# A change to a kernel

A Trainium2 kernel in Tile for eight cores. Each change is traced through the code before it is run; then its result is given, and at the end why.

## The inputs

From the reference program:

~~~python
D_MODEL = 2048
BATCH = 1
SEQ = 256
DEPTH = 1
GRID_W = 64
CTX_LEN = 256
GLA_HEADS = 8
GLA_DK = 64
GLA_DV = 128
GLA_RANK = 16
GLA_TAU = 16.0
GLA_CHUNK = 64
DIFF_HEADS = 8
DIFF_DQK = 64
DIFF_DV = 128
D_FF = 5632
CONV_W = 3
Q_BLOCK = 128
ROPE_THETA = 10000.0
EPS = 1e-6
GLA_QK = GLA_HEADS * GLA_DK
GLA_V = GLA_HEADS * GLA_DV
DIFF_QK = DIFF_HEADS * 2 * DIFF_DQK
DIFF_V = DIFF_HEADS * DIFF_DV
IN_SIZES = [GLA_QK, GLA_QK, GLA_V, GLA_V, GLA_RANK, GLA_RANK, DIFF_QK, DIFF_QK, DIFF_V]
D_IN = sum(IN_SIZES)
IN_OFFSETS = [int(v) for v in np.cumsum(IN_SIZES)[:-1]]
kernel_name = "hybrid_gla_diffattn_convffn_dit_block"
~~~

The reference program's inputs, by name, type and shape, before any split over the cores:

~~~text
x: bfloat16 [1, 256, 2048]
c: bfloat16 [1, 2048]
ctx: bfloat16 [1, 256, 2048]
c_ctx: bfloat16 [2048]
w_ada: bfloat16 [1, 2048, 12288]
b_ada: bfloat16 [1, 12288]
norm1_w: bfloat16 [1, 2048]
w_in: bfloat16 [1, 2048, 6176]
w_a_up_f: bfloat16 [1, 16, 512]
b_a_f: bfloat16 [1, 512]
w_a_up_b: bfloat16 [1, 16, 512]
b_a_b: bfloat16 [1, 512]
gla_onorm_w: bfloat16 [1, 128]
diff_qnorm_w: bfloat16 [1, 64]
diff_knorm_w: bfloat16 [1, 64]
lambda_q1: bfloat16 [1, 64]
lambda_k1: bfloat16 [1, 64]
lambda_q2: bfloat16 [1, 64]
lambda_k2: bfloat16 [1, 64]
diff_onorm_w: bfloat16 [1, 128]
w_proj_gla: bfloat16 [1, 1024, 2048]
w_proj_diff: bfloat16 [1, 1024, 2048]
w_gate: bfloat16 [1, 2048, 4096]
b_gate: bfloat16 [1, 4096]
w_out: bfloat16 [1, 2048, 2048]
norm2_w: bfloat16 [1, 2048]
w_up: bfloat16 [1, 2048, 11264]
conv_w: bfloat16 [1, 3, 11264]
conv_b: bfloat16 [1, 11264]
w_down: bfloat16 [1, 5632, 2048]
~~~

## The kernel

This version passes the check below.

~~~python
import math
import numpy as np
import concourse.bass as bass
from concourse import mybir
bf = mybir.dt.bfloat16
f32 = mybir.dt.float32
f16 = mybir.dt.float16
AF = mybir.ActivationFunctionType
OP = mybir.AluOpType
AX = mybir.AxisListType
EPS = 1e-6
D = 2048
LN8 = math.log(0.125)
UP, WG, WP, WO, WIA, WIB, XT, LO, HX, HC, ADA, QK = 0, 45056, 61440, 69632, 77824, 94208, 103424, 119808, 136192, 144448, 152704, 169088
U2 = 32768
def input_shard_spec():
    return {}
def _consts():
    import ml_dtypes
    bfl = ml_dtypes.bfloat16
    ident = np.eye(128, dtype=np.float32)
    rot = np.zeros((128, 128), np.float32)
    for m in range(128):
        if m % 32 < 16:
            rot[m + 16, m] = -1.0
        else:
            rot[m - 16, m] = 1.0
    inv = 10000.0 ** (-np.arange(16, dtype=np.float64) / 16)
    pos = np.arange(256)
    ang = np.zeros((128, 256))
    for p in range(128):
        d = p % 64
        t = (pos // 64) if d < 32 else (pos % 64)
        ang[p] = t * inv[d % 16]
    cf = np.concatenate([rot, np.cos(ang), np.sin(ang)], axis=1).astype(np.float16)
    blk = np.zeros((128, 128), np.float32)
    blk[:64, :64] = 1
    blk[64:, 64:] = 1
    msk = np.zeros((128, 8, 128), np.float32)
    i = np.arange(128)
    for n, m in enumerate([64, 32, 16, 8, 4, 2, 1]):
        msk[:, n, :] = (i[:, None] // (2 * m) == i[None, :] // (2 * m))
    msk[:, 7, :] = 0.25 * np.eye(128)
    cb = np.concatenate([ident, blk, msk.reshape(128, 1024)], axis=1).astype(bfl)
    return cf, cb
def kernel(tc, ins, outs):
    nc = tc.nc
    G = [list(range(8))]
    pid = nc.partition_id()
    V, S, P, T = nc.vector, nc.scalar, nc.gpsimd, nc.tensor
    cf_np, cb_np = _consts()
    cf_d = nc.inline_tensor(cf_np, name="cst_f16")
    cb_d = nc.inline_tensor(cb_np, name="cst_bf16")
    from contextlib import ExitStack
    es = ExitStack()
    big = es.enter_context(tc.sbuf_pool(name="big", bufs=1))
    psp = es.enter_context(tc.psum_pool(name="ps", bufs=1))
    sm = es.enter_context(tc.sbuf_pool(name="sm", bufs=1))
    def B(name, shape, dt, off):
        return big.tile(shape, dt, name=name, offset=off)
    def t(name, shape, dt):
        return sm.tile(shape, dt, name=name)
    NB = {"p": 2, "a": 2, "g": 2, "t": 1, "f": 1}
    def ps(name, shape, dt=f32, tag="a"):
        return psp.tile(shape, dt, name=name, tag=tag, bufs=NB[tag])
    def act(out, in_, func, **kw):
        S.activation(out, in_, func, **kw)
    def inv1p(out, in_):
        act(out, in_, AF.Ln, bias=1.0)
        act(out, out, AF.Exp, scale=-1.0)
    def rms_(out, in_, n):
        act(out, in_, AF.Ln, scale=1.0 / n, bias=epsT[0:in_.shape[0], :])
        return S.activation(out, out, AF.Exp, scale=-0.5)
    S.preload_act_table_set("natural_log_exp_and_others")
    dq_ = nc.sync
    wdep = mybir.DependencyInfo(mybir.DependencyClass.Sync, mybir.DependencyReason.DATA)
    ndep = mybir.DependencyInfo(mybir.DependencyClass.NoSync, mybir.DependencyReason.DATA)
    chain = []
    def order_after(inst, prev):
        tc.add_manual_dep(inst.ins, prev.ins.name, ndep, reason="issue order on one engine")
    def wload(out, in_, win=3, after=None):
        i_ = dq_.dma_start(out=out, in_=in_).ins
        if after is not None:
            tc.add_manual_dep(i_, after.name, wdep, reason="keep the queues free for an exchange")
        elif len(chain) >= win:
            tc.add_manual_dep(i_, chain[-win].name, wdep, reason="bound the number of weight loads in flight")
        chain.append(i_)
    xs = B("xs", [64, D], bf, HX)
    dq_.dma_start(out=xs[0:32, :], in_=ins["ctx"][0, bass.ds(pid * 32, 32), :])
    dq_.dma_start(out=xs[32:64, :], in_=ins["x"][0, bass.ds(pid * 32, 32), :])
    identb_t = t("identb", [128, 256], bf)
    S.dma_start(out=identb_t[:], in_=cb_d[:, 0:256])
    identb, blkb = identb_t[:, 0:128], identb_t[:, 128:256]
    svc = t("svc", [32, 128], bf)
    S.dma_start(out=svc[0:16, :], in_=ins["c"][0, :].rearrange("(r q) -> r q", q=128))
    S.dma_start(out=svc[16:32, :], in_=ins["c_ctx"][:].rearrange("(r q) -> r q", q=128))
    sv0 = t("sv0", [16, 128], bf)
    S.dma_start(out=sv0[0:12, :], in_=ins["b_ada"][0].rearrange("(j m) -> j m", j=6)[:, bass.ds(pid * 256, 256)].rearrange("j (r q) -> j r q", q=128))
    S.dma_start(out=sv0[12:14, :], in_=ins["norm1_w"][0, bass.ds(pid * 256, 256)].rearrange("(r q) -> r q", q=128))
    for rr, nm in ((14, "diff_knorm_w"), (15, "diff_qnorm_w")):
        P.dma_start(out=sv0[rr:rr + 1, :].rearrange("p (a b) -> p a b", a=2), in_=ins[nm][0:1, :].unsqueeze(1).to_broadcast([1, 2, 64]))
    epsT = t("epsT", [128, 1], f32)
    P.memset(epsT[:], EPS)
    onesb_t = t("onesb", [128, 128], bf)
    P.memset(onesb_t[:], 1.0)
    onesf_t = t("onesf", [128, 128], f32)
    P.memset(onesf_t[:], 1.0)
    onesb, onesf = onesb_t[:], onesf_t[:]
    wadav = ins["w_ada"][0].rearrange("(k p) n -> p k n", p=128)
    ada0 = B("ada0", [128, 16, 2, 256], bf, ADA)
    for kq in range(2):
        for j in range(2):
            wload(ada0[:, kq * 8:kq * 8 + 8, j, :], wadav[:, kq * 8:kq * 8 + 8, bass.ds(j * 2048 + pid * 256, 256)], win=4)
    winv = ins["w_in"][0].rearrange("(k p) n -> p k n", p=128)
    wiB = B("wiB", [128, 16, 288], bf, WIB)
    wiA = B("wiA", [128, 16, 512], bf, WIA)
    cb = t("cb", [128, 1024], bf)
    cf = t("cf", [128, 128 + 512], f16)
    def load_wa(j, base):
        for hk in range(2):
            wload(wiA[:, hk * 8:hk * 8 + 8, j * 128:j * 128 + 128], winv[:, hk * 8:hk * 8 + 8, bass.ds(base + pid * 128, 128)])
    wload(wiA[:, 0:8, 128:256], winv[:, 0:8, bass.ds(3104 + 1024 + pid * 128, 128)], win=8)
    sv = t("sv", [128, 128], bf)
    V.memset(sv[:], 0.0)
    sv2 = t("sv2", [128, 128], bf)
    V.memset(sv2[:], 0.0)
    R_BADA, R_N1, R_N2, R_BG, R_BA, R_GON, R_DON, R_QN, R_KN = 0, 12, 14, 16, 20, 21, 22, 15, 14
    R_CB, R_CW, R_CBT, R_CWT = 0, 10, 40, 41
    cps = ps("cps", [128, 32], bf, tag="t")
    T.transpose(cps[:, 0:32], svc[:], identb[0:32, 0:32])
    cT = t("cT", [128, 32], f32)
    ce = t("ce", [128, 32], f32)
    V.tensor_copy(out=cT[:], in_=cps[:])
    cea = S.activation(ce[:], cT[:], AF.Exp, scale=-1.0)
    V.tensor_scalar(ce[:], ce[:], 1.0, None, OP.add)
    V.reciprocal(ce[:], ce[:])
    V.tensor_mul(cT[:, 0:32], cT[:, 0:32], ce[:])
    c4 = t("c4", [128, 16, 4], bf)
    for i in range(2):
        V.tensor_copy(out=c4[:, :, 2 * i], in_=cT[:, 16 * i:16 * i + 16])
        c4i = V.tensor_sub(c4[:, :, 2 * i + 1], cT[:, 16 * i:16 * i + 16], c4[:, :, 2 * i])
    sqj = B("sqj", [64, D], bf, HX + 4096)
    ssx = t("ssx", [64, 1], f32)
    act(sqj[:], xs[:], AF.Square, accum_out=ssx[:])
    rst = t("rst", [64, 1], f32)
    order_after(cea, rms_(rst[:], ssx[:], D))
    dgr = t("dgr", [64, 64], f16)
    V.tensor_scalar(dgr[:], identb[0:64, 0:64], rst[:], None, OP.mult)
    xTm = B("xTm", [128, 2, 16, 32], f16, HC + 1024)
    xtp = [ps("xtp", [128, 8, 64]) for i in range(2)]
    for k in range(16):
        xtl = T.matmul(xtp[k // 8][:, k % 8, :], lhsT=xs[:, k * 128:k * 128 + 128], rhs=dgr[:], start=True, stop=True)
    for i in range(2):
        (V.tensor_copy if i == 0 else S.copy)(out=xTm[:, 1, i * 8:i * 8 + 8, :], in_=xtp[i][:, :, 32:64])
    for i in range(2):
        xtc_ = (V.tensor_copy if i == 0 else S.copy)(out=xTm[:, 0, i * 8:i * 8 + 8, :], in_=xtp[i][:, :, 0:32])
        if i == 0:
            xtc = xtc_
    xT = [B(f"xT{i}", [128, 8, 16, 32], f16, XT + 8192 * i) for i in range(2)]
    AB = t("AB", [128, 8, 2, 2, 2], f32)
    cps0 = ps("cps0", [128, 16], bf, tag="f")
    order_after(T.transpose(cps0[:], sv0[:], identb[0:16, 0:16]), xtl)
    svt0_ = t("svt0", [128, 16], f32)
    svt0 = svt0_[:]
    order_after(V.tensor_copy(out=svt0, in_=cps0[:]), xtc)
    nb0 = t("nb0", [128, 2], f32)
    V.tensor_scalar(nb0[:], svt0[:, 2:4], 1.0, None, OP.add)
    ev, mms = [], []
    def ada_mm(w, cols, n, name, tag="t"):
        p_ = ps(name, [128, 2, n], tag=tag)
        for h in range(2):
            for k in range(16):
                mms.append(T.matmul(p_[:, h, :], lhsT=w[:, k, h * 128:h * 128 + 128], rhs=c4[:, k, cols], start=(k == 0), stop=(k == 15)))
        return ada_ev(p_, n, name)
    def ada_ev(p_, n, name):
        s_ = t(name + "s", [128, 2, n], f32)
        if n == 2:
            i_ = V.tensor_copy(out=s_[:], in_=p_[:])
            order_after(i_, mgi)
        else:
            for h in range(2):
                i_ = V.tensor_copy(out=s_[:, h, :], in_=p_[h][:])
        ev.append(i_.ins)
        return s_
    a0p = [[ps(f"a0_{j}", [128, 4], tag="p"), ps(f"a0_{j}", [128, 4], tag="tf"[j])] for j in range(2)]
    for kq in range(2):
        for j in range(2):
            for h in range(2):
                for k in range(kq * 8, kq * 8 + 8):
                    mms.append(T.matmul(a0p[j][h][:], lhsT=ada0[:, k, j, h * 128:h * 128 + 128], rhs=c4[:, k, :], start=(k == 0), stop=(k == 15)))
    ABm = t("ABm", [128, 2, 2, 2], f32)
    for j in range(2):
        s_ = ada_ev(a0p[j], 4, f"a0_{j}")
        s4 = s_[:].rearrange("p h (c l) -> p c h l", l=2)
        o_ = ABm[:, 1 - j, :, :]
        V.tensor_add(o_, s4[:, :, :, 0], s4[:, :, :, 1])
        V.tensor_add(o_, o_, (nb0[:] if j == 1 else svt0[:, 0:2]).unsqueeze(1).to_broadcast([128, 2, 2]))
    abm = V.tensor_mul(ABm[:, 0, :, :], ABm[:, 0, :, :], svt0[:, 12:14].unsqueeze(1).to_broadcast([128, 2, 2]))
    wload(wiA[:, 8:16, 128:256], winv[:, 8:16, bass.ds(3104 + 1024 + pid * 128, 128)], after=abm.ins)
    wload(wiB[:, :, 64:128], winv[:, :, bass.ds(512 + pid * 64, 64)], after=abm.ins)
    wload(wiB[:, :, 128:160], winv[:, :, 3072:3104], after=abm.ins)
    with tc.collective(replica_groups=G, shared_outs=[xT[1][:], AB[:]], sems=2) as c:
        sx, sab = c.sems
        ix = c.remote_dma_broadcast_einops(xT[1][:].rearrange("p r k t -> p r (k t)"), xTm[:, 1, :, :].rearrange("p k t -> p (k t)"), remote_sem=sx, repeat="R p f -> S p R f")
        iab = c.remote_dma_broadcast_einops(AB[:].rearrange("p r a c h -> p r (a c h)"), ABm[:].rearrange("p a c h -> p (a c h)"), remote_sem=sab, repeat="R p f -> S p R f")
        c.wait_inc(sx, ix, acquire=[xT[1][:]])
        c.wait_inc(sab, iab, acquire=[AB[:]])
    with tc.collective(replica_groups=G, shared_outs=[xT[0][:]], sems=1) as c:
        (sc_,) = c.sems
        ic = c.remote_dma_broadcast_einops(xT[0][:].rearrange("p r k t -> p r (k t)"), xTm[:, 0, :, :].rearrange("p k t -> p (k t)"), remote_sem=sc_, repeat="R p f -> S p R f")
        c.wait_inc(sc_, ic, acquire=[xT[0][:]])
    msk = cb[:]
    dq_.dma_start(out=cf[:], in_=cf_d[:, :])
    q = dq_
    q.dma_start(out=sv[R_N2:R_N2 + 2, :], in_=ins["norm2_w"][0, bass.ds(pid * 256, 256)].rearrange("(r q) -> r q", q=128))
    q.dma_start(out=sv[R_BG:R_BG + 4, :], in_=ins["b_gate"][0].rearrange("(j m) -> j m", j=2)[:, bass.ds(pid * 256, 256)].rearrange("j (r q) -> j r q", q=128))
    for i, nm in enumerate(("b_a_f", "b_a_b")):
        q.dma_start(out=sv[R_BA:R_BA + 1, 64 * i:64 * i + 64], in_=ins[nm][0:1, bass.ds(pid * 64, 64)])
    for rr, nm in ((R_GON, "gla_onorm_w"), (R_DON, "diff_onorm_w")):
        q.dma_start(out=sv[rr:rr + 1, :], in_=ins[nm][0:1, :])
    Wa = t("Wa", [128, 128], bf)
    V.memset(Wa[:], 0.0)
    q.dma_start(out=Wa[64:80, 0:64], in_=ins["w_a_up_f"][0, :, bass.ds(pid * 64, 64)])
    q.dma_start(out=Wa[80:96, 64:128], in_=ins["w_a_up_b"][0, :, bass.ds(pid * 64, 64)])
    load_wa(0, 3104)
    wload(wiB[:, :, 0:64], winv[:, :, bass.ds(pid * 64, 64)])
    load_wa(3, 1024)
    load_wa(2, 3104 + 2048)
    dq_.dma_start(out=cb[:], in_=cb_d[:, 256:1280])
    rotf, cosT, sinT = cf[:, 0:128], cf[:, 128:384], cf[:, 384:640]
    wload(wiB[:, :, 160:288], winv[:, :, bass.ds(2048 + pid * 128, 128)])
    lamb = t("lamb", [128, 4, 64], bf)
    for i, nm in enumerate(("lambda_q1", "lambda_q2", "lambda_k1", "lambda_k2")):
        q.dma_start(out=lamb[:, i, :], in_=ins[nm][0, :].partition_broadcast(128))
    adaj = {}
    def load_ada(j, off, after=None):
        adaj[j] = B(f"ada{j}", [128, 16, 256], bf, off)
        for hk in range(2):
            wload(adaj[j][:, hk * 8:hk * 8 + 8, :], wadav[:, hk * 8:hk * 8 + 8, bass.ds(j * 2048 + pid * 256, 256)], after=after)
    load_ada(2, ADA)
    load_ada(4, ADA + 8192)
    wg = B("wg", [128, 16, 512], bf, WG)
    wgv = ins["w_gate"][0].rearrange("(k p) n -> p k n", p=128)
    for g in range(2):
        for hk in range(2):
            wload(wg[:, hk * 8:hk * 8 + 8, g * 256:g * 256 + 256], wgv[:, hk * 8:hk * 8 + 8, bass.ds(g * 2048 + pid * 256, 256)])
    xo = t("xo", [128, 2, 256], bf)
    dq_.dma_start(out=xo[:], in_=ins["x"][0].rearrange("(a p) n -> p a n", p=128)[:, :, bass.ds(pid * 256, 256)])
    wp = B("wp", [128, 2, 8, 256], bf, WP)
    for i, nm in enumerate(("w_proj_gla", "w_proj_diff")):
        wload(wp[:, i, :, :], ins[nm][0].rearrange("(k p) n -> p k n", p=128)[:, :, bass.ds(pid * 256, 256)])
    qt = B("qt", [128, 8, 256], bf, QK)
    kt = B("kt", [128, 8, 256], bf, QK + 4096)
    P.memset(qt[:], 0.0)
    P.memset(kt[:], 0.0)
    def warm(n, prev, rhs):
        w_ = ps("warm", [128, 512], tag="f")
        for _ in range(n):
            i_ = T.matmul(w_[:], lhsT=identb, rhs=rhs, start=True, stop=True)
            order_after(i_, prev)
            prev = i_
        return prev
    warm(8, mms[-1], qt[:, 0:2, :].rearrange("p a b -> p (a b)"))
    hx = B("hx", [128, 16, 256], f16, HX)
    hc = B("hc", [128, 16, 256], f16, HC)
    last_hi = None
    for ci, h_ in ((0, hx), (1, hc)):
        for k in range(16):
            a_ = AB[:, k // 2, 0, ci, k % 2:k % 2 + 1]
            b_ = AB[:, k // 2, 1, ci, k % 2:k % 2 + 1]
            o_ = h_[:, k, :].rearrange("p (r t) -> p r t", t=32)
            i_ = xT[1 - ci][:, :, k, :]
            if k % 3 != 2 and k % 5 != 4:
                last_hi = V.tensor_scalar(o_, i_, a_, b_, OP.mult, OP.add)
            elif k % 3 != 2:
                P.tensor_scalar(o_, i_, a_, b_, OP.mult, OP.add)
            else:
                act(o_, i_, AF.Identity, scale=a_, bias=b_)
        if ci == 0:
            first_hi = last_hi
    def group(name, w, c0, m, ci, tag="p"):
        p_ = ps(name, [128, 256], tag=tag)
        h_ = (hx, hc)[ci]
        for k in range(16):
            i_ = T.matmul(p_[0:m, :], lhsT=w[:, k, c0:c0 + m], rhs=h_[:, k, :], start=(k == 0), stop=(k == 15))
        gmm.append(i_)
        return p_
    gmm = []
    kr = B("kr", [128, 512], f16, LO)
    qr = B("qr", [128, 256], f16, LO + 1024)
    def qk_norm(n, p_, wcol, out):
        sq = B(f"sq{n}", [128, 256], bf, LO + 1536 + 512 * n)
        act(sq[:], p_[:], AF.Square)
        sp = ps("nsp", [128, 256], tag="f")
        T.matmul(sp[:], lhsT=blkb, rhs=sq[:], start=True, stop=True)
        rq = B(f"rq{n}", [128, 256], f32, LO + 3072 + 1024 * n)
        rms_(rq[:], sp[:], 64)
        V.scalar_tensor_tensor(out=out, in0=p_[:], scalar=svt0[:, wcol:wcol + 1], in1=rq[:], op0=OP.mult, op1=OP.mult)
    def rope(n, src, out):
        rp_ = ps("rotp", [128, 256], tag="f")
        T.matmul(rp_[:], lhsT=rotf, rhs=src, start=True, stop=True)
        t1 = B(f"t1{n}", [128, 256], f32, LO + 6144 + 1024 * n)
        t2 = B(f"t2{n}", [128, 256], f32, LO + 8192 + 1024 * n)
        (P if n == 0 else V).tensor_tensor(out=t1[:], in0=src, in1=cosT, op=OP.mult)
        V.tensor_tensor(out=t2[:], in0=rp_[:], in1=sinT, op=OP.mult)
        V.tensor_add(out, t1[:], t2[:])
    p_dk = group("dk", wiA, 128, 128, 0, "a")
    svp = ps("svp", [128, 128], bf, tag="t")
    order_after(T.transpose(svp[:], sv[:], identb), gmm[-1])
    svt = t("svt", [128, 128], f32)
    order_after(V.tensor_copy(out=svt[:], in_=svp[:]), first_hi)
    dw = t("dw", [128, 1], f32)
    V.tensor_scalar(dw[:], svt[:, R_DON:R_DON + 1], 0.8, None, OP.mult)
    kn = B("kn", [128, 256], f16, LO + 10240)
    qn = B("qn", [128, 256], f16, LO + 10752)
    qk_norm(0, p_dk, R_KN, kn[:])
    rope(0, kn[:], kr[:, 256:512])
    p_k = group("gk", wiB, 64, 96, 0)
    gaT = B("gaT", [128, 2, 256], bf, U2 + 11264)
    S.copy(out=gaT[64:96, 1, :], in_=p_k[64:96, :])
    K2 = B("K2", [128, 256], bf, U2 + 10752)
    V.tensor_copy(out=K2[0:64, :], in_=p_k[0:64, :])
    S.copy(out=K2[64:128, ::-1], in_=p_k[0:64, :])
    p_dkc = group("dkc", wiA, 128, 128, 1, "a")
    qk_norm(2, p_dkc, R_KN, kr[:, 0:256])
    p_kc = group("gkc", wiB, 64, 96, 1)
    S.copy(out=gaT[64:96, 0, :], in_=p_kc[64:96, :])
    K2c = t("K2c", [128, 256], bf)
    V.tensor_copy(out=K2c[0:64, :], in_=p_kc[0:64, :])
    S.copy(out=K2c[64:128, :], in_=p_kc[0:64, :])
    zp = ps("zp", [128, 2, 256], tag="g")
    for g in (1, 0):
        T.matmul(zp[0:64, g, :], lhsT=Wa[64:96, 0:64], rhs=gaT[64:96, g, :], start=True, stop=True)
        T.matmul(zp[64:128, g, :], lhsT=Wa[64:96, 64:128], rhs=gaT[64:96, g, ::-1], start=True, stop=True)
    p_dq = group("dq", wiA, 0, 128, 0, "a")
    qk_norm(1, p_dq, R_QN, qn[:])
    rope(1, qn[:], qr[:])
    p_q = group("gq", wiB, 0, 64, 0)
    Q2 = B("Q2", [128, 256], bf, U2 + 10240)
    V.tensor_copy(out=Q2[0:64, :], in_=p_q[0:64, :])
    S.copy(out=Q2[64:128, ::-1], in_=p_q[0:64, :])
    ba = svt[:, R_BA:R_BA + 1]
    az = B("az", [128, 2, 256], f32, 32768)
    mz = B("mz", [128, 2, 256], f32, 34816)
    beta = t("beta", [128, 2, 256], f32)
    act(az[:], zp[:], AF.Abs, bias=ba)
    V.tensor_scalar(mz[:], zp[:], ba, 0.0, OP.add, OP.min)
    act(az[:], az[:], AF.Exp, scale=-1.0)
    act(az[:], az[:], AF.Ln, bias=1.0)
    for g in (0, 1):
        V.tensor_tensor_scan(beta[:, g, :], mz[:, g, :], az[:, g, :], 0.0, OP.add, OP.subtract)
    bc, bx = beta[:, 0, :], beta[:, 1, :]
    bend = t("bend", [128, 1], f32)
    V.tensor_scalar(bend[:], bc[:, 255:256], 1.0 / 16, None, OP.mult)
    Fc = t("Fc", [128, 256], bf)
    act(Fc[0:64, :], bc[0:64, :], AF.Exp, scale=-1.0 / 16, bias=bend[0:64, :])
    act(Fc[64:128, ::-1], bc[64:128, :], AF.Exp, scale=-1.0 / 16, bias=bend[64:128, :])
    kcT = t("kcT", [128, 256], bf)
    V.tensor_mul(kcT[:], K2c[:], Fc[:])
    kcp = ps("kcp", [128, 2, 128], bf, tag="t")
    for i in range(2):
        T.transpose(kcp[:, i, :], kcT[:, i * 128:i * 128 + 128], identb)
    kcs = t("kcs", [128, 2, 128], bf)
    V.tensor_copy(out=kcs[:], in_=kcp[:])
    lnc = t("lnc", [128, 1], f32)
    V.memset(lnc[:], LN8)
    E0 = t("E0", [128, 256], bf)
    act(E0[:], bx, AF.Exp, scale=1.0 / 16, bias=lnc[:])
    qxp = t("qxp", [128, 256], bf)
    V.tensor_mul(qxp[0:64, :], Q2[0:64, :], E0[0:64, :])
    V.tensor_mul(qxp[64:128, ::-1], Q2[64:128, :], E0[64:128, :])
    Dl = B("Dl", [128, 8, 2, 128], f32, 103424)
    Fl = B("Fl", [128, 2, 8, 128], bf, 111616)
    for l in range(8):
        m = 128 >> l
        nb = 256 // (2 * m)
        src = bx.rearrange("p (n h m) -> p n h m", h=2, m=m)
        dst = Dl[:, l, :, :].rearrange("p h (n m) -> p n h m", m=m)
        for h in range(2):
            (V if l < 4 else P).tensor_tensor(out=dst[:, :, h, :], in0=src[:, :, h, :], in1=src[:, :, 1, 0:1].to_broadcast([128, nb, m]), op=OP.subtract)
    act(Fl[:, 0, :, :], Dl[:, :, 0, :], AF.Exp, scale=-1.0 / 16)
    act(Fl[:, 1, :, :], Dl[:, :, 1, :], AF.Exp, scale=1.0 / 16, bias=lnc[:])
    for l in range(8):
        m = 128 >> l
        def vw(a, h):
            return a.rearrange("p (n h m) -> p n h m", h=2, m=m)[:, :, h, :]
        for r0, st_ in ((0, 1), (64, -1)):
            lqt = V.tensor_tensor(out=vw(qt[r0:r0 + 64, l, ::st_], 1), in0=vw(Q2[r0:r0 + 64, :], 1),
                            in1=Fl[r0:r0 + 64, 1, l, :].rearrange("p (n m) -> p n m", m=m), op=OP.mult)
            (P if l < 4 else V).tensor_tensor(out=vw(kt[r0:r0 + 64, l, ::st_], 0), in0=vw(K2[r0:r0 + 64, :], 0),
                            in1=Fl[r0:r0 + 64, 0, l, :].rearrange("p (n m) -> p n m", m=m), op=OP.mult)
    yab = t("yab", [128, 2, 256], bf)
    def onorm(op_, name):
        osq = B(name + "sq", [128, 256], bf, U2 + (2048 if name == "d" else 2560))
        act(osq[:], op_[:], AF.Square)
        sp_ = ps(name + "sp", [128, 256], tag="a" if name == "d" else "g")
        T.matmul(sp_[:], lhsT=onesb, rhs=osq[:], start=True, stop=True)
        rr = B(name + "rr", [128, 256], f32, U2 + (0 if name == "d" else 1024))
        rms_(rr[:], sp_[:], 128)
        return rr
    lp = t("lp", [128, 2, 64], f32)
    order_after(V.tensor_mul(lp[:], lamb[:, 0:2, :], lamb[:, 2:4, :]), lqt)
    le = t("le", [128, 2], f32)
    V.tensor_reduce(out=le[:], in_=lp[:], axis=AX.X, op=OP.add)
    act(le[:], le[:], AF.Exp)
    nlam = t("nlam", [128, 1], f32)
    V.tensor_sub(nlam[:], le[:, 1:2], le[:, 0:1])
    V.tensor_scalar(nlam[:], nlam[:], -0.2, None, OP.add)
    Pm = B("Pm", [128, 2, 2, 512], bf, 144448)
    aT = B("aT", [128, 4, 256], bf, 150592)
    for i in range(2):
        sums = t(f"sums{i}", [128, 2], f32)
        for m in range(2):
            sp = ps("sp", [128, 512])
            T.matmul(sp[:], lhsT=qr[m * 64:m * 64 + 64, i * 128:i * 128 + 128], rhs=kr[m * 64:m * 64 + 64, :], start=True, stop=True)
            mx = t(f"mx{i}{m}", [128, 1], f32)
            V.reduce_max(out=mx[:], in_=sp[:], axis=AX.X)
            V.tensor_scalar(mx[:], mx[:], -0.125, None, OP.mult)
            act(Pm[:, i, m, :], sp[:], AF.Exp, scale=0.125, bias=mx[:], accum_out=sums[:, m:m + 1])
        rc = t(f"rc{i}", [128, 2], f32)
        V.reciprocal(rc[:], sums[:])
        V.tensor_mul(rc[:, 1:2], rc[:, 1:2], nlam[:])
        dgs = []
        for m in range(2):
            d_ = B(f"dgs{i}{m}", [128, 128], bf, HC + 4096 + 256 * (2 * i + m))
            V.tensor_scalar(d_[:], identb, rc[:, m:m + 1], None, OP.mult)
            dgs.append(d_)
        ap_ = ps("ap_", [128, 4, 128])
        for n in range(4):
            for m in range(2):
                T.matmul(ap_[:, n, :], lhsT=Pm[:, i, m, n * 128:n * 128 + 128], rhs=dgs[m][:], start=(m == 0), stop=(m == 1))
        S.copy(out=aT[:, :, i * 128:i * 128 + 128], in_=ap_[:])
    vt = t("vt", [128, 4, 256], bf)
    for n in (0, 1, 2, 3):
        p_ = ps("v", [128, 256], tag="p")
        h_ = (hc, hx)[n // 2]
        for k in range(16):
            T.matmul(p_[:], lhsT=h_[:, k, (n % 2) * 128:(n % 2) * 128 + 128], rhs=wiA[:, k, 256:512], start=(k == 0), stop=(k == 15))
        S.copy(out=vt[:, n, :], in_=p_[:])
    dvt, gvt = vt[:, :, 0:128], vt[:, :, 128:256]
    stp = ps("stp", [128, 128], tag="g")
    for i in range(2):
        T.matmul(stp[:], lhsT=kcs[:, i, :], rhs=gvt[:, i, :], start=(i == 0), stop=(i == 1))
    st = t("st", [128, 128], bf)
    S.copy(out=st[:], in_=stp[:])
    Smm = B("Smm", [128, 2, 8, 128], bf, 115712)
    def rev(ap3, i):
        hi_ = 255 - i * 128
        lo_ = hi_ - 128
        return slice(hi_, lo_ if lo_ >= 0 else None, -1)
    for i in range(2):
        f_ = slice(i * 128, i * 128 + 128)
        b_ = rev(None, i)
        for hh in range(2):
            sc = ps("sc", [128, 4, 128], tag="g")
            for n in range(4):
                l = 1 + hh * 4 + n
                if l < 8:
                    T.matmul(sc[:, n, :], lhsT=kt[:, l, f_], rhs=qt[:, l, f_], start=True, stop=True)
                else:
                    T.matmul(sc[:, n, :], lhsT=K2[0:64, f_], rhs=Q2[0:64, f_], start=True, stop=True)
            V.tensor_tensor(out=Smm[:, i, hh * 4:hh * 4 + 4, :].rearrange("p a b -> p (a b)"), in0=sc[:].rearrange("p a b -> p (a b)"),
                            in1=msk[:, hh * 512:hh * 512 + 512], op=OP.mult)
    xc = ps("xc", [128, 2, 128], tag="g")
    T.matmul(xc[:, 0, :], lhsT=kt[:, 0, 0:128], rhs=qt[:, 0, 128:256], start=True, stop=True)
    T.matmul(xc[:, 1, :], lhsT=kt[:, 0, 128:256], rhs=qt[:, 0, 0:128], start=True, stop=True)
    Xc = t("Xc", [128, 2, 128], bf)
    S.copy(out=Xc[:], in_=xc[:])
    og = ps("og", [128, 256], tag="g")
    for i in range(2):
        f_ = slice(i * 128, i * 128 + 128)
        o_ = og[:, f_]
        T.matmul(o_, lhsT=st[:], rhs=qxp[:, f_], start=True, stop=False)
        T.matmul(o_, lhsT=gvt[:, 3 - i, :], rhs=Xc[:, 1 - i, :], start=False, stop=False)
        for l in range(8):
            T.matmul(o_, lhsT=gvt[:, 2 + i, :], rhs=Smm[:, i, l, :], start=False, stop=(l == 7))
    p_gr = group("gr", wiB, 160, 128, 0)
    egr = B("egr", [128, 256], f32, U2 + 5120)
    act(egr[:], p_gr[:], AF.Exp, scale=-1.0)
    inv1p(egr[:], egr[:])
    Gg = B("Gg", [128, 256], f32, U2 + 6144)
    V.tensor_mul(Gg[:], p_gr[:], egr[:])
    od = ps("od", [128, 256])
    for n in range(4):
        T.matmul(od[:], lhsT=dvt[:, n, :], rhs=aT[:, n, :], start=(n == 0), stop=(n == 3))
    rd = onorm(od, "d")
    yabd = V.scalar_tensor_tensor(out=yab[:, 1, :], in0=od[:], scalar=dw[:], in1=rd[:], op0=OP.mult, op1=OP.mult)
    rg = onorm(og, "g")
    V.tensor_mul(rg[:], rg[:], og[:])
    V.scalar_tensor_tensor(out=yab[:, 0, :], in0=rg[:], scalar=svt[:, R_GON:R_GON + 1], in1=Gg[:], op0=OP.mult, op1=OP.mult)
    gt = B("gt", [128, 4, 256], f32, 119808)
    for j in range(4):
        p_ = group(f"gate{j}", wg, j * 128, 128, 0, tag="p")
        nb_ = t(f"nb{j}", [128, 1], f32)
        V.tensor_scalar(nb_[:], svt[:, R_BG + j:R_BG + j + 1], -1.0, None, OP.mult)
        act(gt[:, j, :], p_[:], AF.Exp, scale=-1.0, bias=nb_[:])
        inv1p(gt[:, j, :], gt[:, j, :])
    wo = B("wo", [128, 16, 256], bf, WO)
    wov = ins["w_out"][0].rearrange("(k p) n -> p k n", p=128)
    for hk in range(2):
        wload(wo[:, hk * 8:hk * 8 + 8, :], wov[:, hk * 8:hk * 8 + 8, bass.ds(pid * 256, 256)], after=yabd.ins if hk else None)
    load_ada(3, HC, after=yabd.ins)
    cbv = ins["conv_b"][0].rearrange("(g m) -> g m", g=2)
    cwv = ins["conv_w"][0].rearrange("j (g m) -> (j g) m", g=2)
    for v_, r_, n in ((cbv, R_CB, 2), (cwv, R_CW, 6)):
        q.dma_start(out=sv2[r_:r_ + 2 * n, :], in_=v_[:, bass.ds(pid * 704 + 416, 256)].rearrange("a (r q) -> r a q", q=128))
        q.dma_start(out=sv2[r_ + 2 * n:r_ + 3 * n, 0:32], in_=v_[:, bass.ds(pid * 704 + 672, 32)])
        q.dma_start(out=sv2[r_ + 2 * n:r_ + 3 * n, 32:128], in_=v_[:, bass.ds(pid * 704, 96)])
        q.dma_start(out=sv2[r_ + 3 * n:r_ + 5 * n, :], in_=v_[:, bass.ds(pid * 704 + 96, 256)].rearrange("a (r q) -> r a q", q=128))
    for g in range(2):
        q.dma_start(out=sv2[R_CBT:R_CBT + 1, 64 * g:64 * g + 64], in_=ins["conv_b"][0:1, bass.ds(g * 5632 + pid * 704 + 352, 64)])
        q.dma_start(out=sv2[R_CWT:R_CWT + 3, 64 * g:64 * g + 64], in_=ins["conv_w"][0, :, bass.ds(g * 5632 + pid * 704 + 352, 64)])
    upv = ins["w_up"][0].rearrange("(k p) n -> p k n", p=128)
    up = B("up", [128, 16, 1408], bf, UP)
    def load_up(part, hk, after=None):
        for d_, src, w_ in (((0, 416, 288), (704, 5632 + 352, 352)), ((288, 0, 416), (1056, 5632, 352)))[part]:
            wload(up[:, hk * 8:hk * 8 + 8, d_:d_ + w_], upv[:, hk * 8:hk * 8 + 8, bass.ds(src + pid * 704, w_)], after=after)
    yall = [B(f"yall{i}", [128, 8, 256], bf, XT + 4096 * i) for i in range(2)]
    with tc.collective(replica_groups=G, shared_outs=[yall[0][:], yall[1][:]], sems=2) as c:
        incs = [c.remote_dma_broadcast_einops(yall[i][:], yab[:, i, :], remote_sem=c.sems[i], repeat="R p f -> S p R f") for i in range(2)]
        for i in range(2):
            c.wait_inc(c.sems[i], incs[i], acquire=[yall[i][:]])
    mg = [B(f"mg{h}", [128, 256], bf, LO + 12288 + 512 * h) for h in range(2)]
    pj = {}
    for h in range(2):
        for ty in range(2):
            pj[ty, h] = ps("pj", [128, 256], tag="gp"[ty])
            for k in range(8):
                lpj = T.matmul(pj[ty, h][:], lhsT=wp[:, ty, k, h * 128:h * 128 + 128], rhs=yall[ty][:, k, :], start=(k == 0), stop=(k == 7))
            mt = B(f"mt{ty}{h}", [128, 256], f32, LO + 8192 + 1024 * (ty * 2 + h))
            V.tensor_mul(mt[:], pj[ty, h][:], gt[:, ty * 2 + h, :])
            pj[ty, h] = mt
        mgi = V.tensor_add(mg[h][:], pj[0, h][:], pj[1, h][:])
    for hk in range(2):
        load_up(0, hk, after=mgi.ins)
    ad = {}
    def ada_vec(j):
        s_ = ada_mm(adaj[j], slice(0, 2), 2, f"ad{j}")
        ad[j] = t(f"adv{j}", [128, 2], f32)
        V.tensor_add(ad[j][:], s_[:, :, 0], s_[:, :, 1])
        V.tensor_add(ad[j][:], ad[j][:], svt0[:, 2 * j:2 * j + 2])
    m0 = len(mms)
    ada_vec(2)
    order_after(mms[m0], lpj)
    ada_vec(4)
    svp2 = ps("svp2", [128, 128], bf, tag="t")
    T.transpose(svp2[:], sv2[:], identb)
    svt2 = t("svt2", [128, 128], f32)
    V.tensor_copy(out=svt2[:], in_=svp2[:])
    A2 = t("A2", [128, 2], f32)
    V.scalar_tensor_tensor(out=A2[:], in0=ad[4][:], scalar=1.0, in1=svt[:, R_N2:R_N2 + 2], op0=OP.add, op1=OP.mult)
    xop = ps("xop", [128, 2, 256], bf, tag="t")
    for h in range(2):
        for i in range(2):
            T.transpose(xop[:, h, i * 128:i * 128 + 128], xo[:, i, h * 128:h * 128 + 128], identb)
    xoT = t("xoT", [128, 2, 256], bf)
    S.copy(out=xoT[:], in_=xop[:])
    idf = t("idf", [128, 128], f32)
    P.tensor_copy(out=idf[:], in_=identb)
    mall = [B(f"mall{h}", [128, 8, 256], bf, QK + 4096 * h) for h in range(2)]
    with tc.collective(replica_groups=G, shared_outs=[mall[0][:], mall[1][:]], sems=2) as c:
        incs = [c.remote_dma_broadcast_einops(mall[h][:], mg[h][:], remote_sem=c.sems[h], repeat="R p f -> S p R f") for h in range(2)]
        for h in range(2):
            c.wait_inc(c.sems[h], incs[h], acquire=[mall[h][:]])
    xn = t("xn", [128, 2, 256], f32)
    yp = [t(f"yp{h}", [128, 258], bf) for h in range(2)]
    xsq = B("xsq", [128, 2, 256], bf, LO + 13312)
    wop = [ps("wop", [128, 256], tag="p") for h in range(2)]
    for part in range(2):
        if part:
            ada_vec(3)
        for h in range(2):
            for r_ in range(8):
                lwo = T.matmul(wop[h][:], lhsT=wo[:, 2 * r_ + part, h * 128:h * 128 + 128], rhs=mall[part][:, r_, :],
                         start=(part == 0 and r_ == 0), stop=(part == 1 and r_ == 7))
    ypi = []
    for h in range(2):
        V.scalar_tensor_tensor(out=xn[:, h, :], in0=wop[h][:], scalar=ad[2][:, h:h + 1], in1=xoT[:, h, :], op0=OP.mult, op1=OP.add)
        act(xsq[:, h, :], xn[:, h, :], AF.Square)
        V.tensor_copy(out=yp[h][:, 256:257], in_=ad[3][:, h:h + 1])
        V.tensor_sub(yp[h][:, 257:258], ad[3][:, h:h + 1], yp[h][:, 256:257])
        ypi.append(V.tensor_scalar(yp[h][:, 0:256], xn[:, h, :], A2[:, h:h + 1], None, OP.mult).ins)
    s2p = ps("s2p", [128, 2], tag="t")
    for i in range(2):
        for h in range(2):
            T.matmul(s2p[:, i:i + 1], lhsT=xsq[:, h, i * 128:i * 128 + 128], rhs=onesb[:, 0:1], start=(h == 0), stop=(h == 1))
    s2 = t("s2", [128, 2], f32)
    V.tensor_copy(out=s2[:], in_=s2p[:])
    yg = [B(f"yg{h}", [128, 8, 258], bf, HX + 4128 * h) for h in range(2)]
    s2all = t("s2all", [128, 8, 2], f32)
    with tc.collective(replica_groups=G, shared_outs=[yg[0][:], yg[1][:], s2all[:]], sems=3) as c:
        incs = [c.remote_dma_broadcast_einops(d_[:], s_, remote_sem=c.sems[n], repeat="R p f -> S p R f")
                for n, (d_, s_) in enumerate(((yg[0], yp[0][:]), (yg[1], yp[1][:]), (s2all, s2[:])))]
        for n, d_ in enumerate((yg[0], yg[1], s2all)):
            c.wait_inc(c.sems[n], incs[n], acquire=[d_[:]])
    warm(8, lwo, cb[:, 0:512])
    for hk in range(2):
        load_up(1, hk, after=ypi[1])
    wdv = ins["w_down"][0].rearrange("(r f) n -> f r n", f=704)
    wd = []
    for i in range(6):
        m = 128 if i < 5 else 64
        w_ = B(f"wd{i}", [m, 8, 256], bf, WIA + 4096 * i)
        for p0, p1, c0 in ((0, 32, 672), (32, 128, 0)) if i == 2 else ((0, m, (416, 544, 0, 96, 224, 352)[i]),):
            wload(w_[p0:p1], wdv[c0:c0 + p1 - p0, :, bass.ds(pid * 256, 256)])
        wd.append(w_)
    load_ada(5, ADA + 8192)
    FT = XT + 8192
    acs, ga = [], [B(f"gat{i}", [128 if i < 5 else 64, 8, 256], bf, WG + 4096 * i) for i in range(6)]
    def up_mm(p_, i, g, part):
        for r_ in range(8):
            k = 2 * r_ + part
            c_ = g * 768 + i * 128 if i < 5 else 640
            l_ = up[:, k, c_:c_ + 128]
            T.matmul(p_[:], lhsT=l_, rhs=yg[part][:, r_, :], start=(part == 0 and r_ == 0), stop=(part == 1 and r_ == 7))
    upp = {}
    for i in range(2):
        for g in range(2):
            upp[i, g] = ps("upp", [128, 258], tag="pg"[g])
            up_mm(upp[i, g], i, g, 0)
    sa = t("sa", [128, 2], f32)
    V.tensor_reduce(out=sa[:], in_=s2all[:].rearrange("p r t -> p t r"), axis=AX.X, op=OP.add)
    act(sa[:], sa[:], AF.Ln, scale=1.0 / D, bias=epsT[:])
    act(sa[:], sa[:], AF.Exp, scale=-0.5)
    dg2 = B("dg2", [128, 2, 128], f32, FT + 20160)
    for i in range(2):
        V.tensor_scalar(dg2[:, i, :], identb, sa[:, i:i + 1], None, OP.mult)
    r2p = ps("r2p", [128, 256])
    T.matmul(r2p[:], lhsT=onesf, rhs=dg2[:].rearrange("p a b -> p (a b)"), start=True, stop=True)
    r2R = B("r2R", [128, 256], f32, FT + 19136)
    r2c = S.copy(out=r2R[:], in_=r2p[:])
    order_after(S.preload_act_table_set("silu_and_others"), r2c)
    def conv(p_, i, g):
        if i < 5:
            cbc = svt2[:, R_CB + 2 * i + g:R_CB + 2 * i + g + 1]
            cw = [svt2[:, R_CW + i * 6 + j * 2 + g:R_CW + i * 6 + j * 2 + g + 1] for j in range(3)]
        else:
            cbc = svt2[:, R_CBT:R_CBT + 1]
            cw = [svt2[:, R_CWT + j:R_CWT + j + 1] for j in range(3)]
        u = big.tile([128, 258], bf, name="u", tag="u", bufs=3, offset=FT)
        sc = big.tile([128, 3], f32, name="scol", tag="scol", bufs=3, offset=FT + 1632)
        V.tensor_reduce(out=sc[:, 0:1], in_=p_[:, 256:258], axis=AX.X, op=OP.add)
        V.tensor_mul(u[:, 1:257], p_[:, 0:256], r2R[:])
        V.tensor_scalar(u[:, 0:258:257], sc[:, 0:1].to_broadcast([128, 2]), -1.0, None, OP.mult)
        P.tensor_add(sc[:, 1:2], cw[0], cw[1])
        P.tensor_add(sc[:, 1:2], sc[:, 1:2], cw[2])
        V.scalar_tensor_tensor(out=sc[:, 2:3], in0=sc[:, 0:1], scalar=sc[:, 1:2], in1=cbc, op0=OP.mult, op1=OP.add)
        a1 = big.tile([128, 256], f32, name="a1", tag="a1", bufs=3, offset=FT + 1728)
        a2 = big.tile([128, 256], f32, name="a2", tag="a2", bufs=4, offset=FT + 4800)
        act(a1[:], u[:, 1:257], AF.Identity, scale=cw[1], bias=sc[:, 2:3])
        V.scalar_tensor_tensor(out=a1[:], in0=u[:, 0:256], scalar=cw[0], in1=a1[:], op0=OP.mult, op1=OP.add)
        V.scalar_tensor_tensor(out=a2[:], in0=u[:, 2:258], scalar=cw[2], in1=a1[:], op0=OP.mult, op1=OP.add)
        return a2
    for i in range(6):
        ac = B(f"ac{i}", [128 if i < 5 else 64, 256], bf, FT + 10944 + 512 * i)
        res = []
        for g in range(2 if i < 5 else 1):
            if (i, g) not in upp:
                upp[i, g] = ps("upp", [128, 258], tag="pg"[g])
                up_mm(upp[i, g], i, g, 0)
            up_mm(upp[i, g], i, g, 1)
            res.append(conv(upp[i, g], i, g))
        sg = big.tile([128, 256], f32, name="sg", tag="sg", bufs=2, offset=FT + 8896)
        if i < 5:
            act(sg[:], res[0][:], AF.Silu)
            V.tensor_mul(ac[:], sg[:], res[1][:])
        else:
            act(sg[64:128, :], res[0][0:64, :], AF.Silu)
            V.tensor_mul(ac[:], sg[64:128, :], res[0][64:128, :])
        acs.append(ac)
    with tc.collective(replica_groups=G, shared_outs=[g_[:] for g_ in ga], sems=6) as c:
        incs = [c.remote_dma_broadcast_einops(ga[i][:], acs[i][:], remote_sem=c.sems[i], repeat="R p f -> S p R f") for i in range(6)]
        for i in range(6):
            c.wait_inc(c.sems[i], incs[i], acquire=[ga[i][:]])
    xnp = ps("xnp", [128, 2, 256])
    for i in range(2):
        for h in range(2):
            T.transpose(xnp[:, i, h * 128:h * 128 + 128], xn[:, h, i * 128:i * 128 + 128], idf[:])
    xnt = B("xnt", [128, 2, 256], f32, FT + 17088)
    S.copy(out=xnt[:], in_=xnp[:])
    ada_vec(5)
    dg5 = B("dg5", [128, 2, 128], f32, FT + 22208)
    for h in range(2):
        V.tensor_scalar(dg5[:, h, :], identb, ad[5][:, h:h + 1], None, OP.mult)
    g2q = ps("g2q", [128, 256], tag="f")
    T.matmul(g2q[:], lhsT=onesf, rhs=dg5[:].rearrange("p a b -> p (a b)"), start=True, stop=True)
    g2b = B("g2b", [128, 256], f32, FT + 21184)
    S.copy(out=g2b[:], in_=g2q[:])
    fin = [B(f"fin{i}", [128, 256], bf, FT + 16064 + 512 * i) for i in range(2)]
    fall = [B(f"fall{i}", [128, 8, 256], bf, HC + 128 + 4096 * i) for i in range(2)]
    for tt in range(2):
        dp = ps("dn", [128, 256])
        for i in range(6):
            for rr in range(8):
                T.matmul(dp[:], lhsT=ga[i][:, rr, tt * 128:tt * 128 + 128], rhs=wd[i][:, rr, :],
                         start=(i == 0 and rr == 0), stop=(i == 5 and rr == 7))
        f1 = B(f"f1{tt}", [128, 256], f32, FT + 14016 + 1024 * tt)
        V.tensor_mul(f1[:], dp[:], g2b[:])
        V.tensor_add(fin[tt][:], f1[:], xnt[:, tt, :])
    with tc.collective(replica_groups=G, shared_outs=[fall[0][:], fall[1][:]], sems=2) as c:
        incs = [c.remote_dma_broadcast_einops(fall[i][:], fin[i][:], remote_sem=c.sems[i], repeat="R p f -> S p R f") for i in range(2)]
        for i in range(2):
            c.wait_inc(c.sems[i], incs[i], acquire=[fall[i][:]])
    ov = outs[0][0].rearrange("(a p) (r n) -> p a r n", p=128, r=8)
    for tt in range(2):
        (nc.sync, nc.scalar)[tt].dma_start(out=ov[:, tt, :, :], in_=fall[tt][:])
    es.close()
~~~

## The check

Each version is built for the chip and then run in the instruction-level simulator with its race detector on. The run must end, and the outputs must be finite and agree with the reference within bounds. A version can fail by a data race, a semaphore race, a deadlock, NaN or inf, wrong values, a read of memory that it has not written, or a refusal by the build. The simulator fills memory that was never written with NaN and refuses most reads of bytes that still belong to an earlier tile. Tile gives a tile its slot at its first write; tiles of one tag take their slots in the order in which the code first writes them, while other ready work may be reordered; a deadlock over slots is found when the kernel is built.

## Change 1, to the kernel above

~~~diff
--- before.py
+++ after.py
@@ -249,6 +249,15 @@
     wp = B("wp", [128, 2, 8, 256], bf, WP)
     for i, nm in enumerate(("w_proj_gla", "w_proj_diff")):
         wload(wp[:, i, :, :], ins[nm][0].rearrange("(k p) n -> p k n", p=128)[:, :, bass.ds(pid * 256, 256)])
+    wo = B("wo", [128, 16, 256], bf, WO)
+    wov = ins["w_out"][0].rearrange("(k p) n -> p k n", p=128)
+    wload(wo[:, 0:8, :], wov[:, 0:8, bass.ds(pid * 256, 256)])
+    upv = ins["w_up"][0].rearrange("(k p) n -> p k n", p=128)
+    up = B("up", [128, 16, 1408], bf, UP)
+    def load_up(part, hk, after=None):
+        for d_, src, w_ in (((0, 416, 288), (704, 5632 + 352, 352)), ((288, 0, 416), (1056, 5632, 352)))[part]:
+            wload(up[:, hk * 8:hk * 8 + 8, d_:d_ + w_], upv[:, hk * 8:hk * 8 + 8, bass.ds(src + pid * 704, w_)], after=after)
+    load_up(0, 0)
     qt = B("qt", [128, 8, 256], bf, QK)
     kt = B("kt", [128, 8, 256], bf, QK + 4096)
     P.memset(qt[:], 0.0)
@@ -283,6 +292,8 @@
         h_ = (hx, hc)[ci]
         for k in range(16):
             i_ = T.matmul(p_[0:m, :], lhsT=w[:, k, c0:c0 + m], rhs=h_[:, k, :], start=(k == 0), stop=(k == 15))
+            if k == 0 and 0 < len(gmm) < 6:
+                order_after(i_, gmm[-1])
         gmm.append(i_)
         return p_
     gmm = []
@@ -495,10 +506,7 @@
         V.tensor_scalar(nb_[:], svt[:, R_BG + j:R_BG + j + 1], -1.0, None, OP.mult)
         act(gt[:, j, :], p_[:], AF.Exp, scale=-1.0, bias=nb_[:])
         inv1p(gt[:, j, :], gt[:, j, :])
-    wo = B("wo", [128, 16, 256], bf, WO)
-    wov = ins["w_out"][0].rearrange("(k p) n -> p k n", p=128)
-    for hk in range(2):
-        wload(wo[:, hk * 8:hk * 8 + 8, :], wov[:, hk * 8:hk * 8 + 8, bass.ds(pid * 256, 256)], after=yabd.ins if hk else None)
+    wload(wo[:, 8:16, :], wov[:, 8:16, bass.ds(pid * 256, 256)], after=yabd.ins)
     load_ada(3, HC, after=yabd.ins)
     cbv = ins["conv_b"][0].rearrange("(g m) -> g m", g=2)
     cwv = ins["conv_w"][0].rearrange("j (g m) -> (j g) m", g=2)
@@ -510,11 +518,6 @@
     for g in range(2):
         q.dma_start(out=sv2[R_CBT:R_CBT + 1, 64 * g:64 * g + 64], in_=ins["conv_b"][0:1, bass.ds(g * 5632 + pid * 704 + 352, 64)])
         q.dma_start(out=sv2[R_CWT:R_CWT + 3, 64 * g:64 * g + 64], in_=ins["conv_w"][0, :, bass.ds(g * 5632 + pid * 704 + 352, 64)])
-    upv = ins["w_up"][0].rearrange("(k p) n -> p k n", p=128)
-    up = B("up", [128, 16, 1408], bf, UP)
-    def load_up(part, hk, after=None):
-        for d_, src, w_ in (((0, 416, 288), (704, 5632 + 352, 352)), ((288, 0, 416), (1056, 5632, 352)))[part]:
-            wload(up[:, hk * 8:hk * 8 + 8, d_:d_ + w_], upv[:, hk * 8:hk * 8 + 8, bass.ds(src + pid * 704, w_)], after=after)
     yall = [B(f"yall{i}", [128, 8, 256], bf, XT + 4096 * i) for i in range(2)]
     with tc.collective(replica_groups=G, shared_outs=[yall[0][:], yall[1][:]], sems=2) as c:
         incs = [c.remote_dma_broadcast_einops(yall[i][:], yab[:, i, :], remote_sem=c.sems[i], repeat="R p f -> S p R f") for i in range(2)]
@@ -531,28 +534,25 @@
             V.tensor_mul(mt[:], pj[ty, h][:], gt[:, ty * 2 + h, :])
             pj[ty, h] = mt
         mgi = V.tensor_add(mg[h][:], pj[0, h][:], pj[1, h][:])
-    for hk in range(2):
-        load_up(0, hk, after=mgi.ins)
     ad = {}
-    def ada_vec(j):
-        s_ = ada_mm(adaj[j], slice(0, 2), 2, f"ad{j}")
+    def ada_vec(j, tag="t"):
+        s_ = ada_mm(adaj[j], slice(0, 2), 2, f"ad{j}", tag)
         ad[j] = t(f"adv{j}", [128, 2], f32)
         V.tensor_add(ad[j][:], s_[:, :, 0], s_[:, :, 1])
         V.tensor_add(ad[j][:], ad[j][:], svt0[:, 2 * j:2 * j + 2])
     m0 = len(mms)
     ada_vec(2)
     order_after(mms[m0], lpj)
-    ada_vec(4)
-    svp2 = ps("svp2", [128, 128], bf, tag="t")
-    T.transpose(svp2[:], sv2[:], identb)
-    svt2 = t("svt2", [128, 128], f32)
-    V.tensor_copy(out=svt2[:], in_=svp2[:])
+    ada_vec(4, "f")
+    load_ada(5, ADA, after=mgi.ins)
+    load_up(0, 1, after=mgi.ins)
     A2 = t("A2", [128, 2], f32)
     V.scalar_tensor_tensor(out=A2[:], in0=ad[4][:], scalar=1.0, in1=svt[:, R_N2:R_N2 + 2], op0=OP.add, op1=OP.mult)
-    xop = ps("xop", [128, 2, 256], bf, tag="t")
+    xop = ps("xop", [128, 2, 256], bf)
     for h in range(2):
         for i in range(2):
-            T.transpose(xop[:, h, i * 128:i * 128 + 128], xo[:, i, h * 128:h * 128 + 128], identb)
+            xl = T.transpose(xop[:, h, i * 128:i * 128 + 128], xo[:, i, h * 128:h * 128 + 128], identb)
+            order_after(xl, lpj)
     xoT = t("xoT", [128, 2, 256], bf)
     S.copy(out=xoT[:], in_=xop[:])
     idf = t("idf", [128, 128], f32)
@@ -565,10 +565,13 @@
     xn = t("xn", [128, 2, 256], f32)
     yp = [t(f"yp{h}", [128, 258], bf) for h in range(2)]
     xsq = B("xsq", [128, 2, 256], bf, LO + 13312)
+    warm(3, xl, cb[:, 0:512])
     wop = [ps("wop", [128, 256], tag="p") for h in range(2)]
     for part in range(2):
         if part:
+            m0 = len(mms)
             ada_vec(3)
+            order_after(mms[m0], lwo)
         for h in range(2):
             for r_ in range(8):
                 lwo = T.matmul(wop[h][:], lhsT=wo[:, 2 * r_ + part, h * 128:h * 128 + 128], rhs=mall[part][:, r_, :],
@@ -580,6 +583,10 @@
         V.tensor_copy(out=yp[h][:, 256:257], in_=ad[3][:, h:h + 1])
         V.tensor_sub(yp[h][:, 257:258], ad[3][:, h:h + 1], yp[h][:, 256:257])
         ypi.append(V.tensor_scalar(yp[h][:, 0:256], xn[:, h, :], A2[:, h:h + 1], None, OP.mult).ins)
+    svp2 = ps("svp2", [128, 128], bf, tag="t")
+    order_after(T.transpose(svp2[:], sv2[:], identb), lwo)
+    svt2 = t("svt2", [128, 128], f32)
+    V.tensor_copy(out=svt2[:], in_=svp2[:])
     s2p = ps("s2p", [128, 2], tag="t")
     for i in range(2):
         for h in range(2):
@@ -604,7 +611,6 @@
         for p0, p1, c0 in ((0, 32, 672), (32, 128, 0)) if i == 2 else ((0, m, (416, 544, 0, 96, 224, 352)[i]),):
             wload(w_[p0:p1], wdv[c0:c0 + p1 - p0, :, bass.ds(pid * 256, 256)])
         wd.append(w_)
-    load_ada(5, ADA + 8192)
     FT = XT + 8192
     acs, ga = [], [B(f"gat{i}", [128 if i < 5 else 64, 8, 256], bf, WG + 4096 * i) for i in range(6)]
     def up_mm(p_, i, g, part):
~~~

### Trace

1. The diff in order.
 - Weights: `wo`, `up` and `load_up` are created after `wp`; `wo[:, 0:8]` and `load_up(0, 0)` load there without `after`.
 - `group`: NoSync edges for the second to sixth projection groups.
 - Later: `wo[:, 8:16]` stays after `yabd`; the old `up` creation goes.
 - `load_up(0, hk, after=mgi)` shrinks to hk=1; `ada_vec` gains a tag and `ada_vec(4, "f")` uses it; `load_ada(5, ...)` moves to `ADA`, after `mgi`.
 - `xop` moves from tag t to tag a, its transposes behind `lpj`; `warm(3, xl, ...)` is added; `ada_vec(3)` is ordered behind `lwo`; `svp2`/`svt2` move below `ypi`; the old `load_ada(5, ADA + 8192)` goes.

2. Bytes of `wo`. It is 16*256*2 = 8192 bytes at 69632, ending at 77824, where `wiA` begins. `wp` ends at 69632. No other `B(...)` lies there, so an early first write takes bytes nobody else uses.

3. Bytes of `up`. It is 16*1408*2 = 45056 bytes at 0, so it spans 0 to 45056. One k is 2816 bytes. `load_up(0, 0)` writes k 0..7, bytes 0 to 22528; hk=1 covers 22528 to 45056. Other tiles in that span:
 - `az` 32768..34816 and `mz` 34816..36864;
 - the `onorm` tiles from U2 = 32768 to 35840;
 - `egr` 37888 and `Gg` 38912;
 - `Q2` 43008, `K2` 43520, `gaT` 44032..45056.
 None touches 0..22528, so the bytes actually written early do not clash.

4. Question: does the slot follow the bytes written or the whole tile? A tile gets its slot at its first write, and its release depends on all its accessors. The passing code shows overlapping offsets obeying this. `hc` is 8192 bytes at 144448. `Pm`, at 144448, is written in code before the `vt` loop, which still reads `hc` through `h_ = (hc, hx)[n // 2]` for n = 0, 1. In plain text order those reads would meet `Pm`'s data. The kernel is right only because `Pm` waits for the release of `hc`, which includes the later `vt` reads. That wait is harmless, since the `vt` matmuls need nothing from `Pm`.

5. The same rule applied to `up`. Before the change its first write carried `after=mgi.ins`. By then `gaT`, `K2`, `Q2`, `az`, `mz`, the `onorm` tiles and `Gg` had served: `mgi` needs `yall`, which needs `yab`. Now the first write stands before `gaT`, with only the window `chain[-3]`. `up` takes 0..45056, and its release waits for its last reader, `up_mm(upp[i, g], i, g, 1)` at i=5.

6. Following the chain. `S.copy(out=gaT[64:96, 1, :], ...)` is the first write of `gaT` and needs the release of `up`. The last `up_mm` reads `yg[1]`, from `yp`, from `wop`, from `mall`, from `mg`, from `pj` on `yall`, from `yab`. `yab[:, 0]` needs `og`, which needs `qt`/`kt` and `Smm`, hence `Q2`, `K2` and `beta`. `beta` needs `zp`, and `zp` reads `gaT`. The circle closes: `gaT` waits for `up`, `up` waits for `gaT`. `load_up(0, 1, after=mgi.ins)` is an accessor of `up` in the same circle.

7. Question: could the scheduler give the U2 tiles their bytes first? Their tags differ from that of `up`, so text order does not bind the two. The load of `up` sits behind about ten megabytes of earlier loads, each held by a window of three. `gaT` appears after the first projections, which need only `wiA`, `wiB` and the exchanged `xT`. If `gaT` were written first, `up` would have to wait, with U2 tiles live until the last one. The earlier text position and the absence of a data dependency on compute favour `up` first. How the builder ranks two overlapping offsets is not printed, and neither is whether it tracks explicit offsets by range inside one tile; the latter would make step 3 decisive. This is the open point.

8. `ada5` at `ADA` is 8192 bytes on the bytes of `ada2`. Its load waits for `mgi` and for the release of `ada2`, read by `ada_vec(2)`, whose matmuls follow `lpj`. No `ada5` data feeds that, so no circle. The `ada4` bytes stay untouched.

9. PSUM. Tags sum to 2+2+2+1+1 = 8 banks. `ad4` in f is [128, 2, 2] f32, 16 bytes, and its evacuation precedes the `warm` tile in f. `xop` is 2*256*2 = 1024 bytes in a, within a bank, a transpose writing its input dtype. `wop` holds both p banks while `ad3` uses t, so accumulation is not shared; the Trainium skill's PSUM page says `first_mm` clears a whole bank per quadrant, and these are separate banks.

10. Order edges. `order_after(mms[m0], lwo)` inside part 1 uses the `lwo` of part 0. `svp2` follows the final `lwo`, after `ad3` has left t; neither direction needs the other. `svt2` is first read in `conv`, later. `warm(3, xl, cb[:, 0:512])` reads `cb`, loaded long before. The `group` edges follow text order, and `gk`'s p slots do not depend on later groups.

11. Weighing. Everything but the early first write of `up` closes. That write claims a tile whose upper part is still to be used by `gaT`, `K2`, `Q2`, `az` and others, and its release lies downstream of all of them. The forecast is a deadlock over slots found at the build; the remaining chance of a pass rests on range-wise handling of the two halves.

Verdict before the run: it deadlocks (chance of passing: 30 in 100).

### Result

The version deadlocked.

~~~text
concourse.bass_interp.DeadlockException: Deadlock detected!
Tile gq_532 (needed by I-533, InstMatmult from kernel.py::294) is waiting for a slot of tag 'p' of pool 'ps' (bufs=2); all of that tag's slots are held by gk_427, gkc_474.
Tile gaT_444 (needed by I-445, InstTensorCopy from kernel.py::331) is waiting for a slot of tag 'offset=44032 bytes=1024 bufs=1 align_bytes=32' of pool 'big' (bufs=1); live tiles on the bytes of that tag's free slots: up_335.
Tile Pm_641 (needed by I-649, InstActivation from kernel.py::67) is waiting for a slot of tag 'offset=144448 bytes=4096 bufs=1 align_bytes=32' of pool 'big' (bufs=1); live tiles on the bytes of that tag's free slots: hc_352.
If the tiles on a line above must be live at the same time, raise bufs= for their tag or give some of them another tag.
If tiles on the same bytes must be live at the same time, give one of them other bytes, for example with offset= or a larger ring window.
Core 0, ins I-447, InstTensorCopy from kernel.py::333 deadlocked waiting for instruction I-445, InstTensorCopy from kernel.py::331 to complete in instruction I-447
Core 0, ins I-448, InstTensorCopy from kernel.py::334 deadlocked waiting for instruction I-447, InstTensorCopy from kernel.py::333 to complete in instruction I-448
Core 0, ins I-448, InstTensorCopy from kernel.py::334 deadlocked waiting for instruction I-445, InstTensorCopy from kernel.py::331 to start in instruction I-448
Core 0, ins I-493, InstTensorCopy from kernel.py::340 deadlocked waiting for instruction I-491, InstTensorCopy from kernel.py::338 to complete in instruction I-493
Core 0, ins I-494, InstTensorCopy from kernel.py::341 deadlocked waiting for instruction I-493, InstTensorCopy from kernel.py::340 to complete in instruction I-494
Core 0, ins I-494, InstTensorCopy from kernel.py::341 deadlocked waiting for instruction I-491, InstTensorCopy from kernel.py::338 to start in instruction I-494
[cut]
~~~

## Trying a fix

Steps 5 and 6 found this circle: gaT_444 waits for bytes 44032 to 45056, held by up_335, which the early load_up(0, 0) claimed entire. gk_427 and the Pm_641 line follow from it. The repair must give each k half of up its own tile and release.

~~~diff
--- before.py
+++ after.py
@@ -254,8 +254,8 @@
     wload(wo[:, 0:8, :], wov[:, 0:8, bass.ds(pid * 256, 256)])
     upv = ins["w_up"][0].rearrange("(k p) n -> p k n", p=128)
-    up = B("up", [128, 16, 1408], bf, UP)
+    up = [B(f"up{hk}", [128, 8, 1408], bf, UP + 22528 * hk) for hk in range(2)]
     def load_up(part, hk, after=None):
         for d_, src, w_ in (((0, 416, 288), (704, 5632 + 352, 352)), ((288, 0, 416), (1056, 5632, 352)))[part]:
-            wload(up[:, hk * 8:hk * 8 + 8, d_:d_ + w_], upv[:, hk * 8:hk * 8 + 8, bass.ds(src + pid * 704, w_)], after=after)
+            wload(up[hk][:, :, d_:d_ + w_], upv[:, hk * 8:hk * 8 + 8, bass.ds(src + pid * 704, w_)], after=after)
     load_up(0, 0)
     qt = B("qt", [128, 8, 256], bf, QK)
@@ -618,5 +618,5 @@
             k = 2 * r_ + part
             c_ = g * 768 + i * 128 if i < 5 else 640
-            l_ = up[:, k, c_:c_ + 128]
+            l_ = up[k // 8][:, k % 8, c_:c_ + 128]
             T.matmul(p_[:], lhsT=l_, rhs=yg[part][:, r_, :], start=(part == 0 and r_ == 0), stop=(part == 1 and r_ == 7))
     upp = {}
~~~

The early half holds only 0 to 22528, where no other tile lies. The upper half, 22528 to 45056, is first written after mgi, when gaT, K2, Q2 and the rest have their uses behind them. Sizes and columns stay equal. The remaining risk is a fault hidden so far in the PSUM tag moves or in ada5, whose first 64 bytes fall[1] reuses; ada5 is read before fin is made, so no circle appears there. Chance of passing: 86 in 100.

The patched version passed the check.

The run confirms that two tiles for the halves of `up` let the build finish and the outputs agree; the patched version was not run on a chip. The patch cures the fault without an added edge, and the early loads of `wo` and `up` stay. That `gk_427` and `Pm_641` merely follow is an inference which the pass supports. The split and the change's other hunks ran only together, so none is proven alone. The word "must" in the try is too strong: putting `load_up(0, 0)` back behind `mgi` would break the circle too, but it would give up the early load of `up`.

## Why change 1 failed

A tile at a fixed offset holds its whole byte range from its first write until its last use, however few of the bytes that write fills. The message bears this out: the tile named as live on the wanted bytes had been written only below 22528. Before the change, the first write of `up` carried `after=mgi.ins`, so every other tile between 32768 and 45056 had done its work before `up` claimed the range.

On a chip. The build stops while the instructions are being ordered, so no program exists and nothing reaches a chip.

The trace in hindsight. The forecast was right, by the real cause. Steps 5 and 6 decided it, and both hold. Three statements in step 7 are false, though none changes the forecast. The earlier loads are not each held by a window of three: the `ada0` loads pass `win=4`, the first `wiA` load passes `win=8`, and three loads wait on `after=abm.ins` instead. The first projections also need more than `wiA`, `wiB` and `xT`, since `hx` and `hc` are computed from `AB` as well. And text order does bind `up` and `gaT` although their tags differ: of tiles placed by offset that overlap, Tile keeps the first writes in program order, each waiting for the last use of the tiles written earlier on its bytes. Step 7 partly guessed which tile would be placed first, and left range-wise tracking inside one tile open. The message settles both: `up` was live, and it held bytes that only later loads write, `load_up(0, 1)` and `load_up(1, 1)`. The patched version still contains the items of steps 8 to 10, and it passes.

To carry over. When a load at a fixed offset is moved earlier, check the whole byte span of its tile against every overlapping tile that is first written after the moved write in program order and that the tile's own later loads or reads depend on; a partial write claims all the bytes.
